# A change to a kernel

A Trainium2 kernel in raw Bass. Each change is traced through the code before it is run; then its result is given, and at the end why.

## The inputs

From the reference program:

~~~python
D_MODEL = 1024
BATCH = 1
SEQ = 512
DEPTH = 2
GRID_W = 64
CTX_LEN = 256
N_MIXERS = 2
N_FNET_LAYERS = (DEPTH + 1) // 2
N_RWKV_LAYERS = DEPTH // 2
N_VRES_LAYERS = N_RWKV_LAYERS - 1
FNET_GROUPS = 4
FNET_GROUP_DIM = D_MODEL // FNET_GROUPS
HEAD_SIZE = 64
N_HEADS = D_MODEL // HEAD_SIZE
D_DECAY_LORA = 64
D_AAA_LORA = 64
D_MV_LORA = 32
D_GATE_LORA = 128
N_DIRS = 2
N_EXPERTS = 16
D_EXPERT = 1024
CAPACITY_FACTOR = 2
NORM_EPS = 1e-6
LNX_EPS = 64e-5
HEAD_DIM = 64
N_GROUP_HEADS = 4
GROUP_WIDTH = N_GROUP_HEADS * HEAD_DIM
MIX_WIDTH = 4 * GROUP_WIDTH
MLA_Q_RANK = 256
MLA_KV_RANK = 128
MLA_NOPE = 64
MLA_ROPE = 32
MLA_V = 64
SWA_KV_HEADS = 2
SWA_WINDOW = 128
IDX_HEADS = 8
IDX_DIM = 32
DSA_TOPK = 256
FOX_HEADS = 4
D_FF = 4 * D_MODEL
ROPE_THETA = 10000.0
Q_BLOCK = 128
EPS = 1e-6
IN_WIDTH = sum(IN_SPLITS)
_drawn_inputs = setup_inputs
def setup_inputs(seed=0):
    out = dict(first_inputs(seed))
    for name, value in second_inputs(seed + 1).items():
        if name != "x":
            out[name + "_2"] = value
    return out
def setup_inputs(seed=0):
    import zlib
    import numpy as np
    out = dict(_drawn_inputs(seed))
    spreads = {}
    factors = {'ada_b': 3.033,
     'fnet_bo': 7.535,
     'rw_w1': 3.38,
     'rw_w2': 3.361,
     'rw_lnx_b': 8.0,
     'mla_q_norm_2': 8.0,
     'mla_kv_norm_2': 5.794,
     'swa_sinks_2': 8.0,
     'fox_b_f_2': 3.88}
    for name, (base, spread) in spreads.items():
        noise = np.random.default_rng([zlib.crc32(name.encode()), seed]).standard_normal(out[name].shape)
        drawn = base * np.exp(spread * noise) if base else spread * noise
        out[name] = __import__('jax').numpy.asarray(drawn.astype(out[name].dtype))
    for name, factor in factors.items():
        out[name] = (out[name] * factor).astype(out[name].dtype)
    return out
~~~

## The kernel

This version passes the check below. Parts that the changes do not touch are left out, as marked.

~~~python
import concourse.bass as bass
from concourse import mybir
from contextlib import ExitStack, contextmanager
import itertools
import math
import numpy as np
D = 1024
KT = D // 128
NX, NC = 512, 256
NE = 16
CAPX, CAPC = 2 * NX // NE, 2 * NC // NE
FILL = CAPX + CAPC
HALF = 512
RING = 3
ADA_SLABS, FNET_SLABS, EXPERT_SLABS, RWKV_SLABS, LAYER_SLABS = 12, 3, 6, 9, 24
LATE_SLABS, LATEST_SLABS = 6, 6
SLABS = ADA_SLABS + FNET_SLABS + LATE_SLABS + LATEST_SLABS + 2 * NE * EXPERT_SLABS + RWKV_SLABS + 2 * LAYER_SLABS
WORK = 24 * 1024 + 256 + NX
CH, GC = 64, 4
NCH, NCX = (NX + NC) // CH, NX // CH
# ... lines 21 to 49 left out
_n = 0
for _name, _w in [("C", 2 * 129), ("S", 2 * 128), ("cx", 2 * 257), ("cc", 129), ("sx", 2 * 255), ("sc", 127), ("alt", 386), ("w128", 1024)]:
    FN[_name] = (_n, _n + _w)
# ... lines 53 to 59 stand in the diff
}
RK_PE, RK_DVE, RK_ACT, RK_POOL = [], [], [], []
LV_DVE, LV_ACT, LV_POOL = [], [], []
LEVELS, LOOPED = 6, 5
for _d in range(2):
    _a = 1 - _d
    _zs = iter([("z", _a, _j) for _j in range(1, NCH)])
# ... lines 67 to 106 left out
    elif _k in ("bc", "y"):
# ... lines 108 to 134 left out
ATTENTION = [(_v, _i) for _v in VARIANTS for _i in range(NX // 128)]
# ... lines 136 to 163 left out
AT_BANK, AT_FREE = {}, {}
# ... lines 165 to 180 left out
        self.order, self.last = order, 0
    def next(self, *name):
        at = place_in(self.order, name)
        n, self.last = at - self.last, at
# ... lines 185 to 191 left out
        n, self.last = len(self.order) - self.last, 0
# ... lines 193 to 197 left out
    def at(self, more=0):
# ... lines 199 to 217 left out
EX_BANK = {
# ... lines 219 to 230 left out
    False: {
        "xs0": (0, "dve", "ys0", 1), "xs1": (1, "act", "T1", 1), "putx": (2, "dve", "ys1", 1),
        "g0x": (3, "dve", "sx5", 1), "u0x": (4, "dve", "sx6", 1), "g1x": (5, "dve", "sx7", 1), "T0x": (6, "dve", "sx3", 1),
        "u1x": (7, "dve", "sx4", 1), "d0x": (0, "dve", "xs0", 0), "T1x": (1, "dve", "xs1", 0), "d1x": (2, "dve", "putx", 0),
# ... lines 235 to 240 left out
class Side:
    def __init__(self, eng, K):
        self.eng, self.K = eng, K
# ... lines 244 to 249 stand in the diff
    def next(self, name):
        self.t[name].n += 1
        return self.t[name].at()
    def first_bank(self):
        self.bank = 0
        return self.t["filled"].at()
    def reuses(self):
        return self.bank >= self.width
    def reused(self):
        return self.t["filled"].at(1 - self.width)
    def next_bank(self):
# ... lines 261 to 267 stand in the diff
    def landed(self):
        turn = self.t[self.source()]
        v = 16 * (turn.n // RING + 1)
        for i, per in turn.loops:
            v = i * (16 * per // RING) + v
        return v
# ... lines 274 to 280 stand in the diff
        with self.eng.Fori(0, turns) as i:
            for k, t in self.t.items():
                t.loops.append((i, PER.get(name, {}).get(k, 0)))
            yield i
            for k, t in self.t.items():
                t.loops.pop()
                got = t.n - first[k]
                if got and got != PER.get(name, {}).get(k, 0):
                    self.K.wrong.add((name, k, got))
                if got:
                    t.n = first[k] + PER.get(name, {}).get(k, 0) * turns
def build(nc, slabs_d, vecs_d, tabs1_d, tabs2_d, aux_d, lora_d, x_d, ctx_d, out_d, kv_d):
# ... lines 293 to 297 left out
    with stack:
# ... lines 299 to 302 left out
        ring = [sb(f"ring{s}", [128, KT, HALF]) for s in range(RING)]
        resx, resc = sb("resx", [128, KT, NX]), sb("resc", [128, KT, NC])
        hx, hc = sb("hx", [128, KT, NX]), sb("hc", [128, KT, NC])
# ... lines 306 to 310 left out
        work = sb("work", [128, WORK])
        PB = stack.enter_context(nc.psum_tensor("bank", [128, 8, 512], f32))
        P = [PB[:, i, :] for i in range(8)]
        slab_loaded = [sem(f"slab_loaded{s}") for s in range(2 * RING)]
        at_pe, at_dve, at_act, pe_steps, dve_steps = (sem(n) for n in ("at_pe", "at_dve", "at_act", "pe_steps", "dve_steps"))
        rk_pe, rk_dve, rk_act, rk_pool = (sem(n) for n in ("rk_pe", "rk_dve", "rk_act", "rk_pool"))
        kv_staged, kv_stored, k_loaded, v_loaded, g_loaded = (sem(n) for n in ("kv_staged", "kv_stored", "k_loaded", "v_loaded", "g_loaded"))
# ... lines 318 to 321 left out
        late_summed, late_copied, late_turned, late_placed, late_ready = (sem(n) for n in ("late_summed", "late_copied", "late_turned", "late_placed", "late_ready"))
# ... lines 323 to 326 left out
        gathered, pool_steps = (sem(n) for n in ("gathered", "pool_steps"))
        rt_pe, rt_dve, rt_act, places_loaded = (sem(n) for n in ("rt_pe", "rt_dve", "rt_act", "places_loaded"))
        xs_filled, xs_drained, xs_drained_act = (sem(n) for n in ("xs_filled", "xs_drained", "xs_drained_act"))
        slab_used, filled, drained, fed, mix_used = (sem(n) for n in ("slab_used", "filled", "drained", "fed", "mix_used"))
# ... lines 331 to 338 left out
        def cut(whole, at, *shape):
            n = math.prod(shape)
            v = whole[:, at:at + n]
            if len(shape) == 2:
                v = v.rearrange("p (a b) -> p a b", a=shape[0])
            if len(shape) == 3:
                v = v.rearrange("p (a b c) -> p a b c", a=shape[0], b=shape[1])
            return v
        def flat(t):
            return t[:, :, :].rearrange("p a b -> p (a b)")
        ident, ones, headones = tab("ident"), tab("ones"), tab("headones")
# ... lines 350 to 389 left out
        expert_rows, o = cut(work, o, 768), o + 768
        left, o = cut(work, o, 768), o + 768
# ... lines 392 to 398 left out
        hidTx, o = cut(work, o, KT, 2 * CAPX), o + KT * 2 * CAPX
# ... lines 400 to 410 left out
        token_places = flat(pickx)
        best, best_place = slot[0:48, 0:CAPX], slot[0:48, CAPX:2 * CAPX]
        places_x, gates_x, places_c, gates_c = (slot[:, 2 * CAPX + NE // 2 * q:2 * CAPX + NE // 2 * (q + 1)] for q in range(4))
        before = KT * (NX + NC) + NX + NC
        wide_router, before = cut(work, before, 2, KT, 32), before + 2 * KT * 32
        logit_shift, before = cut(work, before, 6, NE), before + 6 * NE
        less_shift, before = work[0:NE, before:before + 2], before + 2
        token_root, before = cut(work, before, 6), before + 6
        assert before <= 8192
        expert_strips = expert_rows
        sums_d = kv_d[1, 0:KT].rearrange("q p t -> (q p t)").rearrange("(n d) -> n d", d=D)
# ... lines 422 to 437 stand in the diff
        HA, o = cut(work, o, 768), o + 768
        HG, o = cut(work, o, NX), o + NX
        rw0 = o
        Kst, o = cut(work, o, KT, 768), o + KT * 768
        Vst, o = cut(work, o, KT, 768), o + KT * 768
        mixed3 = [[cut(work, o - KT * 768 + 768 * (2 * j + q), 768) for q in range(2)] for j in range(3)]
        diff = cut(work, o, 768)
# ... lines 445 to 451 stand in the diff
        vtile, o = cut(work, o, 768), o + 768
        wa2, o = cut(work, o, 256), o + 256
        g2p, o = cut(work, o, 128), o + 128
        Y, o = cut(work, o, NX), o + NX
        Yc, o = cut(work, o, NX), o + NX
# ... lines 457 to 463 stand in the diff
        assert o <= WORK, o
        o = rw0
        bd, o = cut(work, o, 768), o + 768
# ... lines 467 to 472 left out
        assert o <= rw0 + KT * 768
        NT, MT = [], []
        for names in (NT, MT, MT):
            names.append(cut(work, o, NCH, CH))
# ... lines 477 to 521 left out
        S, o = cut(work, o, HEADS, NX), o + HEADS * NX
# ... lines 523 to 527 left out
        of, rows_b = o2, {}
# ... lines 529 to 596 left out
        def ex_count(order, l, i, name, first=0):
# ... lines 598 to 608 left out
        def rt_done(engine, name):
            order, count = {"pe": (RT_PE, rt_pe), "dve": (RT_DVE, rt_dve), "act": (RT_ACT, rt_act)}[engine]
            return count, place_in(order, (name,))
# ... lines 612 to 649 left out
        def _(sp):
            sp.dma_start(vecs[:, :], vecs_d).then_inc(tables_loaded, 16)
            sp.dma_start(tabs1[:, :], tabs1_d[:, 0:NTAB1]).then_inc(tables_loaded, 16)
            sp.dma_start(resx[:, :, :], x_d.rearrange("(k p) t -> p k t", p=128)).then_inc(tables_loaded, 16)
            sp.dma_start(resc[:, :, :], ctx_d.rearrange("(k p) t -> p k t", p=128)).then_inc(tables_loaded, 16)
            def load(n, first=None):
                sp.dma_start(flat(ring[n % RING]), slabs_d[n] if first is None else slabs_d[first]).then_inc(slab_loaded[n % RING], 16)
# ... lines 657 to 668 stand in the diff
                    for q in range(12):
                        if q in others:
                            engine, step = others[q]
                            if engine == "act":
                                sp.wait_ge(ex_drained_act, ex_act(l, i, step))
                            else:
                                sp.wait_ge(ex_drained, ex_dve(l, i, step))
# ... lines 676 to 690 stand in the diff
            m0 = e0 + NE * EXPERT_SLABS
# ... lines 692 to 698 stand in the diff
                sp.dma_start(wa2, lora_d[p, :, 0:256]).then_inc(k_loaded, 16)
            single(m0, r0 + 3, 48)
            sp.wait_ge(kv_staged, 1)
            sp.dma_start(kv_d[0, 0:KT].rearrange("q p t -> p q t"), Kst).then_inc(kv_stored, 16)
            sp.dma_start(kv_d[0, KT], Kst[:, KT - 1, :]).then_inc(kv_stored, 16)
            single(r0 + 3, r0 + 4, 48)
            sp.wait_ge(kv_stored, 32)
            load_keys(0)
            single(r0 + 4, r0 + 5, 48)
            sp.wait_ge(kv_staged, 2)
            sp.dma_start(kv_d[1, 0:KT].rearrange("q p t -> p q t"), Vst).then_inc(kv_stored, 16)
            sp.dma_start(kv_d[1, KT], Vst[:, KT - 1, :]).then_inc(kv_stored, 16)
            sp.wait_ge(kv_stored, 64)
            def load_values(p):
                sp.dma_start(vtile, kv_d[1, p]).then_inc(v_loaded, 16)
            def load_gate(p):
                sp.dma_start(g2p, lora_d[p, :, 256:384]).then_inc(g_loaded, 16)
            load_values(0)
            load_gate(0)
            with sp.Fori(0, KT) as p:
                sp.wait_ge(*rk_done("dve", p, "ksr"))
                load_keys(p + 1)
                sp.wait_ge(*rk_done("dve", p, "bonus"))
                load_values(p + 1)
                sp.wait_ge(*rk_done("dve", p, "res"))
                load_gate(p)
            sp.wait_ge(slab_used, r0 + 7 - 48)
            load(r0 + 5 + RING)
            load(r0 + 6 + RING)
            for loaded, n in ((k_loaded, 32), (v_loaded, 16), (g_loaded, 16)):
                sp.wait_ge(loaded, n * (KT + 1))
# ... lines 730 to 735 left out
        def _(pe):
# ... lines 737 to 757 left out
            def kept_warm(b, n, width=512):
                for _ in range(n):
                    pe.matmul(b[:, 0:width], ident, tabs1[:, 0:width], start=True, stop=True)
# ... lines 761 to 771 left out
            def dense(segs, first=None, again=None):
                pe.wait_ge(slab_loaded[me.slot()], me.landed())
# ... lines 774 to 784 left out
                pe.drain().then_inc(slab_used, 1)
# ... lines 786 to 794 left out
            def ada_slab(n):
                pe.wait_ge(slab_loaded[me.slot()], me.landed())
# ... lines 797 to 801 left out
                pe.drain().then_inc(slab_used, 1)
            def late_slab(n):
                pe.wait_ge(slab_loaded[me.slot()], me.landed())
                w = me.next_slab()
                bank, q = (P[4], n) if n < 4 else (P[5], n - 4) if n < 6 else (P[2], n - 6) if n < 10 else (P[4], n - 10)
                for k in range(KT):
                    for g in range(4):
                        m = mm(bank[32 * g:32 * g + 32, 128 * q:128 * q + 128], cs[:, k, :], w[:, k, 128 * g:128 * g + 128], k, KT)
                if n in (3, 5, 9, 11):
                    m.then_inc(late_summed, 1)
                pe.drain().then_inc(slab_used, 1)
# ... lines 813 to 819 stand in the diff
            for k in range(KT):
                square_sum(k, [(sqx0, P[6], NX), (sqc0, P[7], NC)])
            me.t["na"].n += 1 + KT
            me.t["nd"].n += KT
            with me.loop("ada", ADA_SLABS // RING - 1):
                for n in range(RING):
                    pe.wait_ge(drained, me.t["filled"].at(1 - RING))
# ... lines 827 to 829 left out
            for n in range(0, ADA_SLABS, 4):
# ... lines 831 to 835 left out
            pe.wait_ge(slab_loaded[me.slot()], me.landed())
# ... lines 837 to 882 left out
            m.then_inc(rt_pe, rt.one("shift"))
# ... lines 884 to 894 left out
            for f in range(KT):
                if f == 2:
                    pe.wait_ge(*rt_done("dve", "shift"))
# ... lines 898 to 900 left out
                if f == 6:
                    pe.wait_ge(*rt_done("dve", "spread"))
# ... lines 903 to 905 left out
                for part in range(2):
# ... lines 907 to 910 left out
                    for g in range(4):
                        m = mm(b[:, 0:n], wsum[part][:, 4 * (f // 4) + g, 128 * (f % 4):128 * (f % 4) + 128], (FE, FO)[part][:, g, :], g, 5 - part)
                        if f == 4 and part == 1 and g == 0:
                            m.then_inc(slab_used, 3)
# ... lines 915 to 918 left out
            raw_logits(range(4, KT)).then_inc(rt_pe, rt.one("raw"))
# ... lines 920 to 922 left out
            def first_routing():
# ... lines 924 to 940 left out
                pe.wait_ge(*rt_done("dve", "rows"))
# ... lines 942 to 946 left out
                pe.wait_ge(*rt_done("dve", "soft"))
                for b, at, first, n in ((P[7], 0, 0, 4), (P[6], 32, 4, 2)):
                    for tt in range(n):
                        turned_to = b[at:at + NE, 128 * tt:128 * tt + 128]
                        if at:
                            m = mm(turned_to, aff[:, first + tt, :], ident, 0, 1)
                        else:
                            m = pe.transpose(turned_to, aff[:, first + tt, :], ident)
# ... lines 955 to 963 stand in the diff
                        m = mm(b[s:s + count, at:at + NE // 2], table[rows, 0:count], ident[rows, rows.start + j:rows.stop:2], 0, 1)
                    return m
                of_x, of_c = slice(0, NE), slice(32, 32 + NE)
                x_places, c_places = [(0, 0), (64, 1)], [(64 * half + 32 * j, j) for half in range(2) for j in range(2)]
                spread(P[7], 0, of_x, CAPX, best_place, x_places)
                spread(P[7], 32, of_c, CAPC, best_place, c_places).then_inc(rt_pe, rt.one("index"))
# ... lines 970 to 978 stand in the diff
                else:
                    second_routing()
                first_experts_or_second(l, ctx)
            def second_routing():
# ... lines 983 to 986 left out
                for k in range(KT):
                    shifted(k)
                    m = mm(P[0][0:NE, :], router[:, l, k, :], hx[:, k, :], k, KT)
# ... lines 990 to 1005 left out
                for tt in range(4):
                    m = pe.transpose(P[7][0:NE, 128 * tt:128 * tt + 128], aff[:, tt, :], ident)
# ... lines 1008 to 1011 left out
                kept_warm(P[1], 12)
                pe.wait_ge(fed, me.next("fed"))
                for tt in range(4):
                    m = pe.transpose(P[7][:, tt * NE:(tt + 1) * NE], slot[0:NE, tt * 128:(tt + 1) * 128], ident[0:NE, 0:NE])
                m.then_inc(filled, me.add("filled"))
                kept_warm(P[1], 2)
# ... lines 1018 to 1025 stand in the diff
                def rows_turned(i):
                    pe.wait_ge(gathered, i * 32 + 32)
                    for half in range(2):
                        b = P[XS_BANK[f"xs{half}"]]
                        for q in range(4):
                            f = 4 * half + q
                            m = pe.transpose(b[:, q * 128:(q + 1) * 128], rowsx[:, f * 128:(f + 1) * 128], ident)
                        m.then_inc(xs_filled, 1)
                    for f in range(KT):
                        m = pe.transpose(P[XS_BANK["xsc"]][:, f * 64:(f + 1) * 64], rowsc[:, f * 128:(f + 1) * 128], ident[0:2 * CAPC, 0:2 * CAPC])
                    m.then_inc(xs_filled, 1)
                def experts(i, by_dma=False):
                    def bank(name):
# ... lines 1039 to 1054 left out
                    def first_half(bx, bcx, sx, sc):
# ... lines 1056 to 1061 left out
                        m.then_inc(slab_used, 1)
                    def second_half(bx, bcx, sx, sc):
                        w = slab()
                        if ctx:
                            for k in range(4, 8):
                                rows_c(bcx, sc, w, k)
                        for k in range(4, 8):
                            m = rows_x(bx, sx, w, k)
                        m.then_inc(ex_filled, 1)
# ... lines 1071 to 1099 left out
                    for h in range(2):
                        for what in "gu":
# ... lines 1102 to 1104 left out
                            bx = bank(f"{what}{h}x")
                            bcx = bank(f"{what}{h}c") if ctx else None
                            first_half(bx, bcx, xsTx, xsTc)
                            second_half(bx, bcx, xsTx, xsTc)
                    d0x, d0c = bank("d0x"), bank("d0c") if ctx else None
                    pe.wait_ge(ex_drained_act, ex_act(l, i, "T0"))
                    first_half(d0x, d0c, hidTx, hidTc)
                    pe.wait_ge(ex_drained, ex_dve(l, i, "hid1"))
                    turned(1)
# ... lines 1114 to 1122 stand in the diff
                        pe.sem_inc(pe_steps)
                        pe.wait_ge(xs_drained_act, i + 2)
                        pe.sem_inc(pe_steps)
                    pe.wait_ge(ex_drained, ex_dve(l, i, "putc" if ctx else "putx"))
                    for half in range(2):
# ... lines 1128 to 1130 left out
                        for f in range(4 * half, 4 * half + 4) if not by_dma else ():
                            b = bank(f"sx{f}")
                            m = mm(b[:, :], ysx[:, f * 128:(f + 1) * 128], putx, 0, 5 if ctx else 1)
                            for tt in range(4 if ctx else 0):
                                m = mm(b[:, tt * 128:(tt + 1) * 128], sum_rows[:, tt, f * 128:(f + 1) * 128], ident, tt + 1, 5)
# ... lines 1136 to 1147 left out
                if ctx:
                    rows_turned(0)
                    pe.wait_ge(late_copied, 2)
                    with me.loop("expert_ctx", NE // 2 - 1) as i:
# ... lines 1152 to 1155 left out
                        experts(i)
                if ctx:
                    for n in range(EARLY_LATE):
# ... lines 1159 to 1165 stand in the diff
                mm(b[:, 0:cols], ones, sq[:, 0, 0:cols], 0, 2)
            me.t["na"].n += KT
            pe.wait_ge(norm_act, me.t["na"].at())
# ... lines 1169 to 1171 left out
            for n in range(LATE_SLABS + EARLY_LATE, LATE_SLABS + LATEST_SLABS):
                late_slab(n)
            pe.wait_ge(late_copied, 4)
# ... lines 1175 to 1178 left out
            pe.wait_ge(slab_loaded[me.slot()], me.landed())
# ... lines 1180 to 1193 left out
            pe.drain().then_inc(slab_used, 1)
# ... lines 1195 to 1202 left out
            def banks(p, *name, after=()):
# ... lines 1204 to 1206 left out
                for engine in ("dve", "act", "pool"):
                    order = {"dve": RK_DVE, "act": RK_ACT, "pool": RK_POOL}[engine]
                    last = max(((-step[1], place_in(order, step[2:])) for step in list(after) + freed if step[0] == engine), default=None)
                    if last:
                        pe.wait_ge(*rk_done(engine, p + last[0], *order[last[1] - 1]))
                for engine, order in (("lvd", LV_DVE), ("lva", LV_ACT), ("lvp", LV_POOL)):
                    last = max(((-step[1], place_in(order, step[2:])) for step in list(after) + freed if step[0] == engine), default=None)
                    if last and p + last[0] >= 0:
                        pe.wait_ge(*lv_done(engine, p + last[0], *order[last[1] - 1]))
# ... lines 1216 to 1273 left out
            def last_level(p, d, g):
                banks(p, "HT", d, LOOPED, g, after=[("lvd", 0, "T", d, LOOPED, g), ("lva", 0, "HT", d, LOOPED, g)])
                level_products(level_banks("last", g), TL, NT[d], g).then_inc(rk_pe, rk.one("HT", d, LOOPED, g))
# ... lines 1277 to 1353 left out
            for what, half in WIDE:
                pe.wait_ge(slab_loaded[me.slot()], me.landed())
# ... lines 1356 to 1376 left out
                if what != "r":
                    pe.drain().then_inc(slab_used, 1)
# ... lines 1379 to 1465 left out
            def at_ready(l, *name, after=()):
                for engine, order in (("dve", AT_DVE), ("act", AT_ACT)):
                    last = max((place_in(order, step[1:]) for step in list(after) + AT_FREE.get(name, []) if step[0] == engine), default=0)
                    if last:
                        pe.wait_ge(*at_done(engine, l, *order[last - 1]))
                pe.sem_inc(pe_steps)
                return P[AT_BANK[name]] if name in AT_BANK else None
            def at_slab():
                pe.wait_ge(slab_loaded[me.slot()], me.landed())
                return me.next_slab()
            with me.loop("layer", 2) as l:
# ... lines 1477 to 1508 left out
                def logits(u, pair):
# ... lines 1510 to 1520 left out
                    if v == "fox":
                        for out, h in zip(outs, pair):
                            pe.matmul(out[:, n - 128:n], ident, tab2("hidden")[:, 384:512], start=False, stop=True).then_inc(at_pe, ak.one("L", u, h))
# ... lines 1524 to 1561 left out
                pe.drain().then_inc(slab_used, 1)
# ... lines 1563 to 1571 left out
                pe.drain().then_inc(slab_used, 1)
# ... lines 1573 to 1599 left out
                pe.drain().then_inc(slab_used, 1)
# ... lines 1601 to 1615 left out
                pe.drain().then_inc(slab_used, 1)
# ... lines 1617 to 1623 left out
                pe.drain().then_inc(slab_used, 1)
# ... lines 1625 to 1631 left out
                pe.drain().then_inc(slab_used, 1)
# ... lines 1633 to 1635 left out
                for u in range(len(ATTENTION)):
                    more = u + 1 < len(ATTENTION)
# ... lines 1638 to 1657 left out
                def block_of(n, a, sums, b, ready=None, turned=None, made=None, last=True):
                    def term(name, left, right, each=None):
                        count = left.shape[1]
                        for k in range(count):
# ... lines 1662 to 1664 left out
                            if name == "p3" and k == 0 and last:
                                m.then_inc(slab_used, 1)
# ... lines 1667 to 1692 left out
                for c in range(2):
                    for sl in range(4):
                        pe.wait_ge(slab_loaded[me.slot()], me.landed())
# ... lines 1696 to 1700 left out
                    for j in range(4):
                        pe.wait_ge(slab_loaded[me.slot()], me.landed())
# ... lines 1703 to 1712 left out
        def _(act):
# ... lines 1714 to 1748 left out
            for k in range(KT):
                act.activation(hx[:, k, 0:256], hx[:, k, 0:256], ACT.Identity, bias=mod[:, 0, 0, k, 0:1], scale=ghalf[:, k, 0:1])
                act.activation(hx[:, k, 257:512], hx[:, k, 257:512], ACT.Copy, scale=ghalf[:, k, 0:1]).then_inc(norm_act, me.add("na"))
# ... lines 1752 to 1754 left out
                act.activation(resc[:, k, :], resc[:, k, :], ACT.Identity, bias=gate_bias[:, k, 1:2])
            act.drain().then_inc(answered, me.add("answered"))
            tile_squares(both)
# ... lines 1758 to 1764 stand in the diff
                act.activation(token_root, P[6][:, 0:6 * NE].rearrange("p (t e) -> p t e", e=NE)[:, :, 0], ACT.Copy)
                act.drain().then_inc(rt_act, rt.one("root"))
                def token_rows(j):
                    tt, half = divmod(j, 2)
                    act.wait_ge(tok_filled, j + 1)
                    act.activation(htok[:, tt, 512 * half:512 * half + 512], P[j % 4][:, :], ACT.Copy, scale=token_root[:, tt:tt + 1]).then_inc(tok_drained, 1)
                for j in range(3):
                    token_rows(j)
                act.wait_ge(*rt_done("dve", "less"))
# ... lines 1774 to 1790 left out
            def second_routing():
# ... lines 1792 to 1796 left out
                for j in range(2 * tiles):
                    tt, half = divmod(j, 2)
                    act.wait_ge(tok_filled, 12 * l + j + 1)
                    act.activation(htok[:, tt, 512 * half:512 * half + 512], P[1 + j % 4][:, :], ACT.Copy).then_inc(tok_drained, 1)
            def expert_pairs(l, ctx):
# ... lines 1802 to 1807 left out
                def experts(i, by_dma=False):
# ... lines 1809 to 1814 left out
                    def turned(h):
# ... lines 1816 to 1819 left out
                        act.activation(hidTx[:, 4 * h:4 * h + 4, :], ex_bank(l, f"T{h}x")[:, :].rearrange("p (q n) -> p q n", q=4),
                                       ACT.Copy).then_inc(ex_drained_act, 1)
# ... lines 1822 to 1837 left out
            def late_place(part):
                act.wait_ge(late_turned, part + 1)
                b, first, n = late_parts[part]
                act.activation(mods[:, 48 + 4 * first:48 + 4 * first + 4 * n, :], b[:, 0:128 * n].rearrange("p (q r) -> p q r", r=32)[:, :, 0:2],
                               ACT.Copy).then_inc(late_placed, 1)
# ... lines 1843 to 1861 left out
            def copied(p, dst, src, *name, scale=1.0):
                act.wait_ge(*rk_done("pe", p, *({"nt": "sb", "ba": "sb"}.get(name[0], name[0]),) + name[1:]))
                act.activation(dst, src, ACT.Copy, scale=scale).then_inc(rk_act, rk.next(*name))
# ... lines 1865 to 1877 left out
            def key_factors(p, d):
                pair = p + 1 if d == 0 else p
                act.wait_ge(*rk_done("act", p if d == 0 else p - 1, "pac", d))
                act.wait_ge(*rk_done("dve", -1, "scan", 0))
                act.activation(kd, bd, ACT.Identity, bias=less_ka[:, pair:pair + 1], scale=rwp[:, pair, 5:6]).then_inc(rk_act, rk.next("ka", d))
            def logs(p, dst, bank, bias, scale, *name):
                act.wait_ge(*rk_done("pe", p, *name))
                act.activation(dst, bank, ACT.Ln, bias=bias, scale=scale).then_inc(rk_act, rk.next(*name))
# ... lines 1886 to 1905 left out
            def inverse_decays(p, d):
                act.wait_ge(*rk_done("dve", p, "scan", d))
                act.activation(E3.rearrange(CHUNKED, c=NCH), scanned(d)[0], ACT.Exp, scale=-DECAY).then_inc(rk_act, rk.next("e3", d))
# ... lines 1909 to 1930 left out
            def level_copies(p, d, l):
                for g in range(2):
                    act.wait_ge(*rk_done("pe", p, "L", d, l - 1, g))
                    act.activation(by_halves(NT[d], g), level_banks("HT", g), ACT.Copy).then_inc(lv_act, 1)
            act.drain().then_inc(lv_act, LV_FIRST)
            for what, half in WIDE:
# ... lines 1937 to 1947 left out
                for b, m4, at, n in wide(what, half):
# ... lines 1949 to 1952 left out
                    act.activation(dst, P[b][:, 0:n], ACT.Copy).then_inc(mix_drained, 1)
# ... lines 1954 to 1963 left out
            for p in range(KT):
                for d in range(2):
# ... lines 1966 to 1974 left out
                    act.activation(AM[d][:, 2 * GC:NCH, CH:128], ONE(rk_bank("mv", d, 2)[:, 0:256]), ACT.Copy).then_inc(lv_act, 1)
# ... lines 1976 to 2042 left out
            with me.loop("layer", 2) as l:
# ... lines 2044 to 2048 left out
                def copied(dst, src, *name, scale=1.0):
                    act.wait_ge(*at_done("pe", l, *name))
                    act.activation(dst, src, ACT.Copy, scale=scale).then_inc(at_act, ak.one(*name))
# ... lines 2052 to 2076 left out
                def weights_back(u, h):
# ... lines 2078 to 2081 left out
                    act.activation(copied_to, at_bank("T", u, h)[:, 0:n], ACT.Copy).then_inc(at_act, ak.one("pt", u, h))
                def roots_back(u):
# ... lines 2084 to 2086 left out
                    act.activation(spread, at_bank("R", u)[:, 0:256], ACT.Copy).then_inc(at_act, ak.one("rb", u))
# ... lines 2088 to 2124 left out
                for u in range(len(ATTENTION)):
                    more = u + 1 < len(ATTENTION)
# ... lines 2127 to 2137 left out
                for n in range(FF):
# ... lines 2139 to 2144 left out
                    act.activation(keep1, ff_result(n, "p1"), ACT.Copy).then_inc(ff_act, 1)
                    act.activation(keep4, ff_result(n, "p4"), ACT.Copy).then_inc(ff_act, 1)
# ... lines 2147 to 2149 left out
            for k in range(KT):
                act.wait_ge(norm_dve, me.next("nd"))
                act.dma_start(out_d[128 * k:128 * k + 128, :], hx[:, k, :]).then_inc(stored, 16)
            act.wait_ge(stored, 16 * KT)
        @block.vector
        def _(v):
# ... lines 2156 to 2245 left out
            v.wait_ge(*rt_done("pe", "shift"))
            v.tensor_copy(less_shift, P[5][0:NE, 0:2]).then_inc(rt_dve, rt.one("shift"))
# ... lines 2248 to 2250 left out
            for f in range(KT):
                if f == 4:
                    v.wait_ge(*rt_done("pe", "spread"))
# ... lines 2254 to 2256 left out
                for part in range(2):
                    v.wait_ge(filled, me.next("filled"))
                    b = me.next_bank()
                    for res, n, j, at in ((resx, NX, 0, 0), (resc, NC, 1, (257, 255)[part])):
                        half = n // 2
                        first, last = res[:, f, part:half + 1 - part], res[:, f, n - 1:half:-1]
# ... lines 2263 to 2270 left out
            def first_routing():
                me.t["na"].n += KT + 1
                v.wait_ge(norm_act, me.t["na"].at())
                v.wait_ge(*rt_done("pe", "raw"))
# ... lines 2275 to 2277 left out
                v.wait_ge(*rt_done("pe", "logits"))
# ... lines 2279 to 2283 left out
                v.wait_ge(*rt_done("act", "exp"))
# ... lines 2285 to 2289 left out
                v.wait_ge(*rt_done("pe", "gates"))
# ... lines 2291 to 2302 left out
                v.tensor_copy(best_place[32:48, 0:CAPC], best_index[32:48, 0:CAPC]).then_inc(rt_dve, rt.one("best"))
                v.wait_ge(*rt_done("pe", "index"))
                v.tensor_copy(index_x[:, :], P[7][:, 0:8])
                v.tensor_scalar(index_c[:, :], P[7][0:2 * CAPC, 32:40], float(NX), None, ALU.add).then_inc(rt_dve, rt.one("index"))
# ... lines 2307 to 2425 left out
                            v.scalar_tensor_tensor(resx[:, f, :], P[EX_BANK["last" if ctx else False][f"sx{f}"][0]][:, :], mod[:, l, 5, f, 0:1], resx[:, f, :], ALU.mult, ALU.add).then_inc(ex_drained, 1)
# ... lines 2427 to 2519 left out
                v.tensor_tensor(by_halves(XT, g), level_banks("last", g),
                                bc(eye2.unsqueeze(1).unsqueeze(1), 128, 2, 3, CH), ALU.add).then_inc(lv_dve, 1)
# ... lines 2522 to 2533 left out
            def remaining_sums():
                v.drain()
                v.tensor_tensor(Rev65, bc(Lx65[:, :, 64:65], 128, NCH, 65), Lx65, ALU.subtract).then_inc(rk_dve, rk.next("scan", 1))
# ... lines 2537 to 2579 left out
            def bonuses(p):
                v.wait_ge(*rk_done("pe", p, "bonus"))
                v.tensor_tensor(bonus[:, p % 2, :], rk_bank("bonus")[:, :], vtile[:, NC:768], ALU.mult).then_inc(rk_dve, rk.one("bonus"))
# ... lines 2583 to 2706 left out
            v.drain().then_inc(slab_used, 2)
# ... lines 2708 to 2733 left out
            with me.loop("layer", 2) as l:
# ... lines 2735 to 2766 left out
                def lowest(u, h):
# ... lines 2768 to 2780 left out
                    bank = at_bank("L", u, h)[:, 0:n]
# ... lines 2782 to 2889 left out
                v.tensor_tensor(h_t["t3"], hx[:, 4:8, 256:512], hx[:, 0:4, 256:512], ALU.subtract).then_inc(ff_turned, 1)
                v.drain()
                v.tensor_tensor(h_t["t1"], hx[:, 0:4, 256:512], hx[:, 0:4, 0:256], ALU.subtract).then_inc(ff_turned, 1)
                v.drain()
                v.tensor_tensor(h_t["t2"], hx[:, 4:8, 256:512], h_t["t1"], ALU.subtract).then_inc(ff_turned, 1)
                v.drain()
                v.tensor_tensor(h_t["t4"], h_t["t2"], hx[:, 4:8, 0:256], ALU.subtract).then_inc(ff_turned, 1)
# ... lines 2897 to 2941 left out
        def _(pool):
# ... lines 2943 to 2956 left out
            pool.wait_ge(slab_loaded[me.slot()], me.landed())
            pool.tensor_copy(w128[0:4, :], flat(me.next_slab())[0:4, FN["w128"][0]:FN["w128"][1]])
            pool.wait_ge(norm_dve, KT)
            for half in range(2):
                pool.wait_ge(slab_loaded[me.slot()], me.landed())
# ... lines 2962 to 2975 left out
            def rows_in(i):
# ... lines 2977 to 2980 left out
                pool.indirect_dma_start(rowsx, None, rows_d, bass.IndirectOffsetOnAxis(index[:, 0:1], 0)).then_inc(gathered, 16)
                pool.indirect_dma_start(rowsc, None, rows_d, bass.IndirectOffsetOnAxis(index[0:2 * CAPC, 1:2], 0)).then_inc(gathered, 16)
            pool.wait_ge(*rt_done("dve", "rows"))
            pool.dma_start(token_places, tabs1_d[:, TAB1["places"][0]:TAB1["places"][1]]).then_inc(places_loaded, 16)
            pool.wait_ge(*rt_done("dve", "index"))
# ... lines 2986 to 2989 left out
            pool.wait_ge(*rt_done("dve", "tables"))
# ... lines 2991 to 3061 left out
            assert rk.rest() == 0
            for p in range(KT):
# ... lines 3064 to 3067 left out
                    masked_scores(before, d, 1)
                    masked_scores(before, d, 2)
                    directions(p, 1 - d)
# ... lines 3071 to 3077 stand in the diff
                def sums(a, s1, s2, s3, s4):
                    pool.tensor_tensor(s3, a["a11"], a["a21"], ALU.subtract).then_inc(ff_pool, 1)
                    pool.tensor_tensor(s1, a["a21"], a["a22"], ALU.add).then_inc(ff_pool, 1)
# ... lines 3081 to 3099 left out
                pool.wait_ge(slab_loaded[me.slot()], me.landed())
# ... lines 3101 to 3105 left out
                for c in range(2):
                    for sl in range(1 - c, 4):
                        pool.wait_ge(slab_loaded[me.slot()], me.landed())
# ... lines 3109 to 3113 left out
                    for j in range(4):
                        n = 12 * c + 8 + j
                        pool.wait_ge(slab_loaded[me.slot()], me.landed())
# ... lines 3117 to 3177 left out
    first = np.zeros((128, 4096))
    def put(name, a, w):
        lo = FN[name][0]
        for j, at in enumerate(range(0, a.shape[0], 128)):
# ... lines 3182 to 3187 left out
    for name, T, at in (("x", 512, 0), ("c", 256, 257)):
# ... lines 3189 to 3305 left out
~~~

## The check

Each version is built for the chip and then run in the instruction-level simulator with its race detector on. The run must end, and the outputs must be finite and agree with the reference within bounds. A version can fail by a data race, a semaphore race, a deadlock, NaN or inf, wrong values, a read of memory that it has not written, or a refusal by the build. The simulator fills memory that was never written with NaN and refuses most reads of bytes that still belong to an earlier tile. The race detector takes semaphore waits and drains, with what follows from them, as order. Queue order serves between TensorE's matmuls and transposes, except in the row-tile case below; on another engine it does not order a compute instruction's write after an earlier compute instruction's read, whatever the distance. It also counts as data races, when nothing orders them, two engines on one PSUM bank and 32-partition quadrant, reads included; two matmuls from different row tiles of one tiling mode into one bank and quadrant; and two Pool instructions in which different Q7 cores both read or both write the same 16 partitions, the cores being counted from each operand's start partition. A wait on an engine's compute instruction covers its earlier compute instructions. Most reads of SBUF or PSUM bytes last written under another tensor's name are refused, padding included.

## Change 1, to the kernel above

~~~diff
--- before.py
+++ after.py
@@ -53,7 +53,7 @@
     _n += _w
 assert _n <= 4096
 PER = {
-    "expert_ctx": dict(slab=12),
+    "expert_ctx": dict(slab=6, more=6),
     "expert": dict(slab=6, more=6, fed=1),
     "layer": dict(slab=24, filled=8, fed=0, asked=1, answered=0, nd=32, na=18, np=2),
     "ada": dict(slab=3, filled=3, fed=0, asked=0, answered=0),
@@ -244,6 +244,7 @@
         self.t = {k: Tally() for k in ("slab", "filled", "fed", "asked", "answered", "nd", "na", "np", "more")}
         self.bank, self.width = 0, 8
         self.doubled = False
+        self.first = False
     def add(self, name):
         self.t[name].n += 1
         return 1
@@ -261,7 +262,8 @@
         self.bank += 1
         return self.K.banks[(self.bank - 1) % self.width]
     def source(self):
-        return "more" if self.doubled and (self.t["slab"].n + self.t["more"].n) % (2 * RING) >= RING else "slab"
+        ahead = self.t["slab"].n + self.t["more"].n + RING * self.first
+        return "more" if self.doubled and ahead % (2 * RING) >= RING else "slab"
     def slot(self):
         name = self.source()
         return self.t[name].n % RING + (RING if name == "more" else 0)
@@ -274,7 +276,7 @@
     def next_slab(self):
         at = self.slot()
         self.t[self.source()].n += 1
-        return self.K.ring[at]
+        return (self.K.first_ring if self.first else self.K.ring)[at]
     @contextmanager
     def loop(self, name, turns):
         first = {k: t.n for k, t in self.t.items()}
@@ -422,16 +424,16 @@
         all_rows_d = kv_d[:, :].rearrange("l q p t -> (l q p t)").rearrange("(n d) -> n d", d=D)
         sum_rows = htok[:, 2:6, :]
         assert o - 2 * D <= WORK - RING * KT * HALF
-        pickc, o = cut(work, o, 2, 2 * CAPC), o + 4 * CAPC
-        wpickc, o = cut(work, o, 2, 2 * CAPC), o + 4 * CAPC
-        xsTc, o = cut(work, o, KT, 2 * CAPC), o + KT * 2 * CAPC
-        gactc, o = cut(work, o, 2, HALF // 2), o + HALF
-        hidc, o = cut(work, o, HALF // 2), o + HALF // 2
+        xsTc = cut(left, 0, KT, 2 * CAPC)
+        gactc, hidc = cut(expert_rows, 0, 2, HALF // 2), expert_rows[:, HALF:HALF + HALF // 2]
         hidTc, o = cut(work, o, KT, 2 * CAPC), o + KT * 2 * CAPC
         putc, o = cut(work, o, NC), o + NC
         ysc, o = cut(work, o, 2, HALF // 2), o + HALF
         assert o <= WORK
         used = o
+        K.first_ring = ring + [hx] + [cut(work, o + q * KT * HALF, KT, HALF) for q in range(RING - 1)]
+        late_at = o + (2 * RING - 4) * KT * HALF - LATEST_SLABS * 128
+        assert late_at + (LATE_SLABS + LATEST_SLABS) * 128 <= WORK - 2 * KT - KT * 32
         K.ring = ring + [cut(work, WORK - (RING - q) * KT * HALF, KT, HALF) for q in range(RING)]
         Rx, o = cut(work, 0, KT + 2, NX), (KT + 1) * NX
         HW, o = cut(work, o, 768), o + 768
@@ -445,7 +447,9 @@
         mixed = [cut(work, o + 768 * (j + 1), 768) for j in range(2)]
         o += 3 * 768
         assert used <= o
-        late = cut(work, o, LATE_SLABS + LATEST_SLABS, 128)
+        late = cut(work, late_at, LATE_SLABS + LATEST_SLABS, 128)
+        def late_rows(n):
+            return (n + LATEST_SLABS) % (LATE_SLABS + LATEST_SLABS)
         EARLY_LATE = 3
         late_parts = ((P[0], 0, 4), (P[1], 4, 2), (P[7], 6, 4), (P[6], 10, 2))
         ktile, o = cut(work, o, 768), o + 768
@@ -457,7 +461,7 @@
         sqs, o = cut(work, o, NX), o + NX
         Zs, o = cut(work, o, 2 * CH), o + 2 * CH
         ETs, o = cut(work, o, 4 * NCH), o + 4 * NCH
-        diffs = [diff, cut(work, o - 4 * NCH - 2 * CH - 3 * NX, 768)]
+        diffs = [diff, vtile]
         less_kk, o = cut(work, o, KT + 1), o + KT + 1
         less_ka, o = cut(work, o, KT + 1), o + KT + 1
         eps, o = cut(work, o, 2), o + 2
@@ -657,12 +661,14 @@
             def load_six(n, first):
                 at = n % (2 * RING)
                 sp.dma_start(K.ring[at].rearrange("p a b -> p (a b)") if at >= RING else flat(ring[at]), slabs_d[first]).then_inc(slab_loaded[at], 16)
+            def load_first(n, first):
+                at = (n - ADA_SLABS - FNET_SLABS) % (2 * RING)
+                sp.dma_start(K.first_ring[at].rearrange("p a b -> p (a b)") if at > RING else flat(K.first_ring[at]), slabs_d[first]).then_inc(slab_loaded[at], 16)
             def single(first, last, apart):
                 for n in range(first, last):
                     sp.wait_ge(slab_used, n + 1 - apart)
                     load(n + RING)
             def experts(l, first, apart):
-                ahead = RING if l == 0 else 2 * RING
                 others = {1: ("act", "g0"), 3: ("dve", "hid0"), 5: ("act", "g1"), 7: ("dve", "hid1"), 10: ("dve", "ys0"), 11: ("dve", "ys1")}
                 def pair(i, last=False):
                     by_pe = 0
@@ -676,15 +682,12 @@
                         else:
                             by_pe += 1
                             sp.wait_ge(slab_used, i * 6 + (first - apart + by_pe))
-                        n = first + q + ahead
-                        if l == 0:
-                            load(n, i * 12 + n)
-                        elif not last or q < 9:
-                            load_six(n, i * 12 + n)
-                with sp.Fori(0, NE // 2 - l) as i:
+                        n = first + q + 2 * RING
+                        if not last or q < 9:
+                            (load_six if l else load_first)(n, i * 12 + n)
+                with sp.Fori(0, NE // 2 - 1) as i:
                     pair(i)
-                if l:
-                    pair(NE // 2 - 1, True)
+                pair(NE // 2 - 1, True)
             for n in range(RING):
                 load(n)
             e0 = ADA_SLABS + FNET_SLABS + LATE_SLABS
@@ -692,7 +695,19 @@
             r0 = m0 + LATEST_SLABS
             e1 = r0 + RWKV_SLABS
             l0 = e1 + NE * EXPERT_SLABS
-            single(0, e0, 0)
+            single(0, ADA_SLABS, 0)
+            f0 = ADA_SLABS + FNET_SLABS
+            sp.wait_ge(*rt_done("pe", "shift"))
+            load_first(f0 + RING, f0 + RING)
+            single(ADA_SLABS, f0, 0)
+            sp.wait_ge(*rt_done("pe", "raw"))
+            load_first(f0 + RING + 1, f0 + RING + 1)
+            load_first(f0 + RING + 2, f0 + RING + 2)
+            for n in range(f0, e0):
+                sp.wait_ge(slab_used, n + 1)
+                if n == f0 + RING:
+                    sp.wait_ge(gathered, 32)
+                load_first(n + 2 * RING, n + 2 * RING)
             experts(0, e0, 0)
             def load_keys(p):
                 sp.dma_start(ktile, kv_d[0, p]).then_inc(k_loaded, 16)
@@ -813,7 +828,7 @@
             def late_rows_turned(part):
                 b, first, count = late_parts[part]
                 for q in range(count):
-                    m = pe.transpose(b[:, 128 * q:128 * q + 128], late[:, first + q, :], ident)
+                    m = pe.transpose(b[:, 128 * q:128 * q + 128], late[:, late_rows(first + q), :], ident)
                 m.then_inc(late_turned, 1)
             for n in range(RING):
                 ada_slab(n)
@@ -955,9 +970,9 @@
                 m.then_inc(rt_pe, rt.one("gates"))
                 for j in range(6, 12):
                     token_rows(j)
-                for n in range(4):
+                me.doubled = me.first = True
+                for n in range(6):
                     late_slab(n)
-                kept_warm(P[5], 4)
                 pe.wait_ge(*rt_done("dve", "best"))
                 def spread(b, at, rows, count, table, places):
                     for s, j in places:
@@ -970,9 +985,8 @@
                 spread(P[6], 8, of_x, CAPX, best, x_places)
                 spread(P[6], 40, of_c, CAPC, best, c_places)
                 mm(P[6][0:CAPX, 16:16 + NE], best_place[of_x, :], ident[of_x, of_x], 0, 1).then_inc(rt_pe, rt.one("tables"))
-                for n in range(4, 6):
-                    late_slab(n)
                 pe.wait_ge(tok_drained, 12)
+                kept_warm(P[1], 12)
             def moe(l, ctx):
                 if ctx:
                     first_routing()
@@ -1018,8 +1032,7 @@
                 pe.wait_ge(fed, me.next("fed"))
                 pe.wait_ge(drained, me.first_bank())
             def first_experts_or_second(l, ctx):
-                me.doubled = l == 1
-                assert not me.doubled or me.t["slab"].n % (2 * RING) == 0
+                me.doubled = True
                 def slab():
                     pe.wait_ge(slab_loaded[me.slot()], me.landed())
                     return me.next_slab()
@@ -1114,9 +1127,9 @@
                     d1x, d1c = bank("d1x"), bank("d1c") if ctx else None
                     first_half(d1x, d1c, hidTx, hidTc)
                     pe.wait_ge(ex_drained_act, ex_act(l, i, "T1"))
-                    second_half(d0x, d0c, hidTx, hidTc)
                     if by_dma:
                         rows_turned(i + 1)
+                    second_half(d0x, d0c, hidTx, hidTc)
                     second_half(d1x, d1c, hidTx, hidTc)
                     if by_dma:
                         pe.wait_ge(xs_drained, i + 2)
@@ -1159,7 +1172,7 @@
                         late_slab(LATE_SLABS + n)
                 pe.wait_ge(ex_drained, ex_dve(l, NE // 2 - 1, "sc1" if ctx else "sx7"))
                 me.first_bank()
-                me.doubled = False
+                me.doubled = me.first = False
             moe(0, True)
             pe.wait_ge(early_added, 1)
             for sq, b, cols in ((sqx, P[6], NX), (sqc, P[7], NC)):
@@ -1758,7 +1771,7 @@
             root(rstd, [(P[6], NX), (P[7], NC)])
             def late_copy(bank, first, n, summed):
                 act.wait_ge(late_summed, summed)
-                act.activation(late[:, first:first + n, :].rearrange("p a b -> p (a b)"), bank[:, 0:128 * n], ACT.Copy).then_inc(late_copied, 1)
+                act.activation(late[:, late_rows(first):late_rows(first) + n, :].rearrange("p a b -> p (a b)"), bank[:, 0:128 * n], ACT.Copy).then_inc(late_copied, 1)
             def first_routing():
                 rt = Steps(RT_ACT)
                 act.wait_ge(*rt_done("pe", "root"))
@@ -3071,7 +3084,7 @@
                 assert rk.rest() == 0
             me.t["na"].n = 3 * (1 + 2 * KT) - KT
             squares_summed(range(1, KT - 1), [sqx3]).then_inc(squares_added, 1)
-            me.t["slab"].n = SLABS - 2 * LAYER_SLABS - NE * EXPERT_SLABS // 2
+            me.t["slab"].n = SLABS - 2 * LAYER_SLABS - NE * EXPERT_SLABS - LATE_SLABS // 2
             me.t["na"].n += 2 * (1 + 2 * KT)
             with me.loop("layer", 2) as l:
                 me.t["slab"].n += 8
~~~

### Trace

1. Hunks in order.
 - PER: `expert_ctx` counts slab=6, more=6.
 - Side: flag `first`, new `source`, and `next_slab` picks `first_ring`.
 - Work map: pickc and wpickc go. xsTc moves to `left`, gactc/hidc to `expert_rows`. `first_ring` = three ring slots, `hx`, two cuts of work. `late` moves, with rotated rows.
 - `diffs[1]` becomes `vtile`.
 - SP: `load_first`, the expert loop six slots deep, new waits on shift, raw and gathered.
 - PE: six late slabs before "best"; warm-up moved to P[1]; `rows_turned` before `second_half(d0…)`.
 - ACT: `late_copy` rows. Pool: slab count.

2. Do slots agree between PE and SP? Indices: f0=15, e0=21, m0=117, r0=123, e1=132. At `me.doubled = me.first = True` slab.n=15 and more=0. Ahead is 15+0+3=18, and 18%6=0, so source is "slab", slot 15%3=0. SP's load(15) goes to ring[0]. Slab 18: slab.n=18, ahead 21%6=3, "more", slot 0+3. SP: `at=(18-15)%6=3`, which is hx. Slabs 19 and 20 take slots 4 and 5. After six late slabs slab=18, more=3, ahead 24%6=0, and slab 21 has at=0. They agree.

3. Does the loop count hold? Each trip uses 12 slabs, 6 per source. `landed` adds i*(16*6//3)=32i, two loads per slot and trip. Trip 0 on slot 0: slab.n=18 gives 16*7; earlier loads on slot 0 are 0,3,6,9,12,15, so slab 21 is the seventh. Middle trip 3 on slot 0: 112+96=208, the 13th; slab 57 is load 6+(57-21)/6+1=13. On slot 3: more=3 gives 32 and slab 24 is the second load there. The last pair, outside the loop: q=0..8 load 111..119; q=6..8 are slabs 117,118,119 with at=0,1,2.

4. The join after the experts. slab.n=66 and more=51 at 117; ahead 120%6=0, slot 0. Three late slabs run before `me.doubled = me.first = False`. Then slab.n=69 expects 16*24 on slot 0. Loads there: six, then 21,27..117, seventeen, making 23. `single(m0, …)` loads 120 as number 24. At e1, slab.n=81 and more=51: sum 132%6=0, slot 0, matching `load_six`. Slot 3 has had 18,24..114, seventeen loads, and more=51 expects the eighteenth. Before the final layers slab.n=276-48-51-48=129; the pool line gives 276-48-96-3=129. Counts close.

5. Can SP's new waits hang? The shift wait comes after `single(0, ADA_SLABS, 0)`, which has issued loads up to 14, so the PE's Fourier slabs are there. `single(12, 15)` needs `slab_used` 15, given by the inc of 3 at f==4. "raw" follows that on the PE. Slabs 15..20 are issued before any wait on late slabs. At n=18 the wait `gathered` 32 needs "index", which needs late slabs 0..5, already loaded. The pool's other conditions for gathering are left out, but nothing printed makes them need slab 24. No cycle in the printed lines.

6. Slot reuse: `load_first(n + 2 * RING)` goes to the slot of slab n, after `slab_used` n+1. In `pair`, q=0,2,4,6,8,9 wait `slab_used` (six per trip, matching i*6), and q=1,3,5,7,10,11 wait the drain of that second half. With d1's first half as q=9 and d0's second as q=10, moving `rows_turned` does not change slab order. Every overwrite has its release.

7. hx as slot 3: is hx still read when slab 18 arrives? ACT writes hx before the Fourier matmuls, and "shift" is a PE step after the table slab's products. The later printed products read `wsum`, `FE` and `FO`, not hx. Lines 837 to 882 are left out, so the last hx read cannot be seen. Reload 24 waits on slab 18's use. The norm that rewrites hx comes after the experts' last PE reads and their drains.

8. Slots 4 and 5 in work start after ysc. They load after PE "raw", which follows the last `wsum` and `FE`/`FO` products. Other tenants of those columns are left out. The builder asserts late_at+1536 <= 25344-16-256=25072; the printed assert bounds o-2048 by 13056 before three more cuts (512+256+512), so o<=16384, while the new assert needs o+8960<=25072, o<=16112. The total cannot be formed.

9. late rows: n=0..5 map to rows 6..11, starting at late_at+768=o+8192, just past slot 5. Rows 0..5 overlap slot 5's last 768 columns, but are written only after late slab 9 or 11 is summed. Slot 5's last slab is 116, read earlier by PE. The `late_summed` wait closes it. `late_rows_turned` uses the same mapping; parts 0–3, 4–5, 6–9, 10–11 stay contiguous.

10. `diffs[1]` at vtile: vtile is 22016..22784 (rw0=6656, Kst to 12800, Vst to 18944, o=21248, ktile to 22016). Does the DMA `load_values(0)` meet a mix still in progress? It waits on `kv_staged` 2, and then 64 of `kv_stored`. Should the r mixes after V use `diffs[1]`, this would be a race. `mixed3[j][q]` has the same parity index as `diffs`, and lies in Vst, which suggests use before Vst is filled. The using lines are left out; this stays open. Its old place lay at Y (23168), which the new late may reach.

11. PE moves. `late_slab(4)` and (5) write P[5] where `kept_warm(P[5], 4)` wrote before, after the less_shift read waited at f==2. Token rows use P[0..3]. The new `kept_warm(P[1], 12)` follows `pe.wait_ge(tok_drained, 12)`, so ACT's reads of P[1] are over.

12. `rows_turned` ahead of d0's second half: could a transpose clear an open accumulation? The PSUM page of the Trainium skill says first_mm clears bits over the whole bank. The xs banks fill all 512 columns, and previously were written while d0 was undrained and d1 open, so a shared bank would have destroyed d0 already. The move skips no drain wait on PE; only slab waits lay between. `xs_drained` waits stay after.

13. xsTc needs 512 of `left`'s 768; gactc 512 plus hidc 256 fills `expert_rows` exactly. Their routing uses lie before gathering as far as printed; strips within the experts are left out.

14. Weighing: counts, slots, waits and banks close. Open are `diffs[1]` against `load_values(0)`, and hidden tenants of work and hx. The riskiest access is the slab load into hx, closed by `sp.wait_ge(*rt_done("pe", "shift"))` as far as printed. A pass is forecast; a data race would be the next likeliest.

Verdict before the run: it passes the check (chance of passing: 68 in 100).

### Result

The version failed with a data race.

~~~text
RaceCondition: Single-core race (core 0)
WRITE(work) without proper synchronization with prior op READ(work) which is DVE instruction #771, but this WRITE is only synchronized with DVE instructions through #727. The current op is SDMA packets on HWDGE queue of SP (qSPDynamicHW) engines 0,1,2,3,4,5,6,7,8,9,10,11,12,13,14,15 (#141 on engine 0).
Prior Instruction I-19333 : DVE TensorScalarPtr wait:S[mix_used]>=39 out=[dt.float32@work_set+20736:[[25344, 128], [1, 512]]] in=[dt.float32@work_set+22272:[[25344, 128], [1, 512]], dt.float32@vecs_sb_set+165:[[607, 128], [1, 1]], dt.float32@hx_set+2560:[[4096, 128], [1, 512]]] op0=AluOpType.mult reverse0=False op1=AluOpType.add reverse1=False apply_transpose=False is_tensor_scalar_addr=False is_scalar_tensor_tensor=True is_tensor_tensor_scan=False negate_second_output=False 
Current Instruction I-295 :  SP DMACopy wait:S[kv_stored]>=64 out=[dt.float32@work_set+22016:[[25344, 128], [1, 768]]] in=[dt.float32@kv_set+884736:[[768, 128], [1, 768]]] queue=qSPDynamicHW mode=Copy oob_is_err=True cce_op=AluOpType.bypass single_packet=False ant_dge_precooked=True  update:S[v_loaded]+=16
~~~

## Trying a fix

Step 10's open race is real: reader #771 takes columns 256 to 768 of `diffs[1]` (22272 is 22016+256); I-295 writes `vtile`. The repair restores the `Y` place for `diffs[1]` and moves late slabs 6 to 11 back to 22016, so both never need `Y`.

~~~diff
--- before.py
+++ after.py
@@ -433,6 +433,6 @@
         used = o
         K.first_ring = ring + [hx] + [cut(work, o + q * KT * HALF, KT, HALF) for q in range(RING - 1)]
-        late_at = o + (2 * RING - 4) * KT * HALF - LATEST_SLABS * 128
-        assert late_at + (LATE_SLABS + LATEST_SLABS) * 128 <= WORK - 2 * KT - KT * 32
+        late_at = o + (2 * RING - 4) * KT * HALF
+        assert late_at + LATE_SLABS * 128 <= WORK - 2 * KT - KT * 32
         K.ring = ring + [cut(work, WORK - (RING - q) * KT * HALF, KT, HALF) for q in range(RING)]
         Rx, o = cut(work, 0, KT + 2, NX), (KT + 1) * NX
@@ -448,7 +448,8 @@
         o += 3 * 768
         assert used <= o
-        late = cut(work, late_at, LATE_SLABS + LATEST_SLABS, 128)
-        def late_rows(n):
-            return (n + LATEST_SLABS) % (LATE_SLABS + LATEST_SLABS)
+        late = [cut(work, late_at, LATE_SLABS, 128), cut(work, o + 768, LATEST_SLABS, 128)]
+        def late_rows(first, n):
+            part, at = divmod(first, LATE_SLABS)
+            return late[part][:, at:at + n, :]
         EARLY_LATE = 3
         late_parts = ((P[0], 0, 4), (P[1], 4, 2), (P[7], 6, 4), (P[6], 10, 2))
@@ -462,5 +463,5 @@
         Zs, o = cut(work, o, 2 * CH), o + 2 * CH
         ETs, o = cut(work, o, 4 * NCH), o + 4 * NCH
-        diffs = [diff, vtile]
+        diffs = [diff, cut(work, o - 4 * NCH - 2 * CH - 3 * NX, 768)]
         less_kk, o = cut(work, o, KT + 1), o + KT + 1
         less_ka, o = cut(work, o, KT + 1), o + KT + 1
@@ -829,5 +830,5 @@
                 b, first, count = late_parts[part]
                 for q in range(count):
-                    m = pe.transpose(b[:, 128 * q:128 * q + 128], late[:, late_rows(first + q), :], ident)
+                    m = pe.transpose(b[:, 128 * q:128 * q + 128], late_rows(first + q, 1)[:, 0, :], ident)
                 m.then_inc(late_turned, 1)
             for n in range(RING):
@@ -1772,5 +1773,5 @@
             def late_copy(bank, first, n, summed):
                 act.wait_ge(late_summed, summed)
-                act.activation(late[:, late_rows(first):late_rows(first) + n, :].rearrange("p a b -> p (a b)"), bank[:, 0:128 * n], ACT.Copy).then_inc(late_copied, 1)
+                act.activation(late_rows(first, n).rearrange("p a b -> p (a b)"), bank[:, 0:128 * n], ACT.Copy).then_inc(late_copied, 1)
             def first_routing():
                 rt = Steps(RT_ACT)
~~~

No mix touches `vtile` any more, so `load_values(0)` meets no mix read. Late slabs 6 to 11 lie where the passing kernel held them; slabs 0 to 5 keep their addresses, so the space bound is unchanged. Slabs 0 to 3 may still share columns with `Y`, but the mixes likely depend on their result. Hidden tenants of the top columns, and faults after this stop, remain the risk. Chance of passing: 68 in 100.

The patched version passed the check.

The run confirms that the patch cures the race: `diffs[1]` has left `vtile`, and `load_values(0)` needs no new wait. The six-slot expert ring stays; the rotated `late` rows go. "So both never need `Y`" is wrong: `diffs[1]` lies there, and late slabs 0 to 5 at `o+8192` may reach it. That the mixes depend on them rests on left-out lines. A wait for the last mix before `load_values(0)` should also remove the reported race; that was not run. The patched version was not run on a chip.

## Why change 1 failed

The message gives the rule: a write must be ordered after an earlier read of the same bytes. What I-295 waited for covers the DVE through #727 only, and the read is #771. Before the change `diffs[1]` began at 23168, past g2p's end, and no printed SP load into work in this phase (ktile, vtile, wa2, g2p) reached it.

The Trainium skill's architecture page calls unsynchronised access to one memory a real hazard, so a chip could mix V data into its result (not run).

The trace in hindsight. Step 10 reached the place and the right pair, then leaned on `mixed3` lying in Vst, "which suggests use before Vst is filled", and left the matter open. Step 14 ranked it below a pass, said that the waits close and named the slab load into hx as the riskiest access.

That may hold for `mixed3`, but it does not bound the use of `diffs[1]`: the reported reader writes from 20736, which is `mixed[1]` (20480) plus 256. `mixed3` starts at 12800, Vst's own start, so a mix that runs once Vst is filled and not yet stored cannot use it and needs the separate `mixed`, which the change kept.

The printed code also pointed to such a mix. Before `kv_staged` 2, SP has waited for only five RWKV slabs, by `single(r0 + 4, r0 + 5, 48)`. The wait `slab_used, r0 + 7 - 48` comes after the pair loop. `if what != "r"` withholds the ordinary release for "r", and `v.drain().then_inc(slab_used, 2)` likely gives it. That placed the "r" slabs likely after V, with no printed wait on their mixes before `load_values(0)`.

Step 10 also saw that the new `late` may reach the old place of `diffs[1]`. The patched version holds the later six slabs at 22016 to 22784, clear of that place.

To carry over. When a compute engine's scratch buffer is moved onto a DMA destination, find the last reads and writes of the scratch and check that the issuing engine's waits before the DMA, with what follows from them, cover those accesses, not only an earlier stage of the same phase.
